# A change to a kernel

A Trainium2 kernel in Tile. Each change is traced through the code before it is run; then its result is given, and at the end why.

## The inputs

From the reference program:

~~~python
D_MODEL = 1024
BATCH = 1
SEQ = 1024
DEPTH = 2
DEC_BATCH = 8
DEC_SEQ = 1
PAST_LEN = 8192
PAGE_SIZE = 128
D_MIX = D_MODEL
D_POOL = D_MIX // 4
POOL_WINDOWS = (2, 4, 8, 16)
POOL_GROUPS = len(POOL_WINDOWS)
POOL_CG = D_POOL // POOL_GROUPS
POOL_BUF = max(POOL_WINDOWS) - 1
HEAD_DIM = 64
D_ATTN = D_MIX // 2
N_HEADS = D_ATTN // HEAD_DIM
N_KV = max(1, N_HEADS // 4)
Q_PER_KV = N_HEADS // N_KV
D_KV = N_KV * HEAD_DIM
WINDOW = 128
BLOCK = 128
ROPE_THETA = 10000.0
QK_EPS = 1e-6
D_RWKV = D_MIX - D_POOL - D_ATTN
RWKV_HEAD = 64
RWKV_HEADS = D_RWKV // RWKV_HEAD
LORA_W = 32
LORA_A = 32
D_SHIFT = 3 * D_RWKV + LORA_W + LORA_A
GN_EPS = 64e-5
NORM_EPS = 1e-6
D_IN = 2 * D_POOL + 2 * D_ATTN + 2 * D_KV + D_SHIFT + D_RWKV
kernel_name = "hymba_pool_swa_rwkv7_step"
_drawn_inputs = setup_inputs
def setup_inputs(seed: int = 0) -> dict:
    key = jax.random.key(seed)
    ks = jax.random.split(key, 32)
    f = jnp.float32
    nrm = lambda kk, shape, sc: jax.random.normal(kk, shape, f) * sc
    uni = lambda kk, shape, lo, hi: jax.random.uniform(kk, shape, f, lo, hi)
    return {
        'x_prompt': nrm(ks[0], (BATCH, SEQ, D_MODEL), 1.0),
        'x_sample': nrm(ks[1], (DEC_BATCH, DEC_SEQ, D_MODEL), 1.0),
        'state_pool': nrm(ks[2], (DEPTH, DEC_BATCH, POOL_BUF, D_POOL), 1.0),
        'cache_swa_k': nrm(ks[3], (DEPTH, DEC_BATCH, WINDOW, N_KV, HEAD_DIM), 1.0),
        'cache_swa_v': nrm(ks[4], (DEPTH, DEC_BATCH, WINDOW, N_KV, HEAD_DIM), 1.0),
        'state_rwkv_shift': nrm(ks[5], (DEPTH, DEC_BATCH, D_SHIFT), 1.0),
        'state_rwkv_wkv': nrm(ks[6], (DEPTH, DEC_BATCH, RWKV_HEADS, RWKV_HEAD, RWKV_HEAD), 0.3),
        'norm_g': 1.0 + nrm(ks[7], (DEPTH, D_MODEL), 0.05),
        'w_in': nrm(ks[8], (DEPTH, D_MODEL, D_IN), D_MODEL ** -0.5),
        'w_out': nrm(ks[9], (DEPTH, D_MIX, D_MODEL), D_MIX ** -0.5),
        'pool_w': nrm(ks[10], (DEPTH, POOL_GROUPS, POOL_CG, POOL_CG), POOL_CG ** -0.5),
        'pool_scale': 1.0 + nrm(ks[11], (DEPTH, D_POOL), 0.1),
        'q_norm_g': 1.0 + nrm(ks[12], (DEPTH, HEAD_DIM), 0.05),
        'k_norm_g': 1.0 + nrm(ks[13], (DEPTH, HEAD_DIM), 0.05),
        'attn_sinks': nrm(ks[14], (DEPTH, N_HEADS), 0.5),
        'rwkv_mu': uni(ks[15], (DEPTH, D_SHIFT), 0.0, 1.0),
        'rwkv_w0': uni(ks[16], (DEPTH, D_RWKV), -5.0, 1.0),
        'rwkv_w_up': nrm(ks[17], (DEPTH, LORA_W, D_RWKV), 0.5 * LORA_W ** -0.5),
        'rwkv_a0': nrm(ks[18], (DEPTH, D_RWKV), 0.5),
        'rwkv_a_up': nrm(ks[19], (DEPTH, LORA_A, D_RWKV), 0.5 * LORA_A ** -0.5),
        'rwkv_k_k': 0.85 + nrm(ks[20], (DEPTH, D_RWKV), 0.05),
        'rwkv_k_a': 1.0 + nrm(ks[21], (DEPTH, D_RWKV), 0.05),
        'rwkv_r_k': nrm(ks[22], (DEPTH, D_RWKV), 0.1),
        'rwkv_ln_g': 1.0 + nrm(ks[23], (DEPTH, D_RWKV), 0.05),
        'rwkv_ln_b': nrm(ks[24], (DEPTH, D_RWKV), 0.02),
    }
def setup_inputs(seed=0):
    import zlib
    import numpy as np
    out = dict(_drawn_inputs(seed))
    spreads = {}
    factors = {'q_norm_g': 8.0, 'attn_sinks': 21.748, 'rwkv_ln_g': 2.802, 'rwkv_ln_b': 7.002}
    for name, (base, spread) in spreads.items():
        noise = np.random.default_rng([zlib.crc32(name.encode()), seed]).standard_normal(out[name].shape)
        drawn = base * np.exp(spread * noise) if base else spread * noise
        out[name] = __import__('jax').numpy.asarray(drawn.astype(out[name].dtype))
    for name, factor in factors.items():
        out[name] = (out[name] * factor).astype(out[name].dtype)
    return out
~~~

## The kernel

This version passes the check below. Parts that the changes do not touch are left out, as marked.

~~~python
import math
from contextlib import ExitStack
import concourse.bass as bass
import concourse.tile as tile
from concourse import mybir
from concourse._compat import with_exitstack
F32 = mybir.dt.float32
F32R = mybir.dt.float32r
I32 = mybir.dt.int32
AF = mybir.ActivationFunctionType
ALU = mybir.AluOpType
AX = mybir.AxisListType
PSUM = bass.MemoryType.PSUM
SEQ = 1024
NB = 8
NT = SEQ + NB
HALF = 512
SPANS = [(0, 520), (520, 512)]
CHUNKS = [[(0, 256), (256, 264)], [(0, 512)]]
CD = math.exp(-0.5)
BIG = 1.0e19
LAT = 1.0
HOP = 1.0
W_DRAM = 6.0
W_MIX = 6.0
W_TOK = 6.0
W_GRAM = 3.0
W_BT = 4.0
W_TRI = 28.0
W_GN = 4.0
W_FIN = 1.0
W_SM = 8.0
W_PM = 1.5
W_POOL = 5.0
DEBUG = True
LN2_20 = float(2.0 ** 20)
C_ID = 0
C_ONE64 = 128
C_SEL = 256
C_GM = 384
C_MC = 512
C_MP = 640
C_SCAN = 768
C_REC = 1024
C_EYE = 1056
C_TI = 1120
C_END = 1376
V_G = 0
V_MU = 8
V_W0 = 15
V_A0 = 17
V_KK = 19
V_KA = 21
V_RK = 23
V_LG = 25
V_LB = 27
V_PS = 29
V_QG = 31
V_KG = 32
V_SK = 33
V_SKS = 41
V_END = 42
IN_TILES = (
# ... lines 64 to 70 left out
def hybrid_step_kernel(ctx: ExitStack, tc: tile.TileContext, I, O):
    nc = tc.nc
    V, S, G, T, D = nc.vector, nc.scalar, nc.gpsimd, nc.tensor, nc.sync
    sb = ctx.enter_context(tc.tile_pool(name="sb", bufs=1))
    pacc = ctx.enter_context(tc.tile_pool(name="pacc", bufs=3, space=PSUM))
    patt = ctx.enter_context(tc.tile_pool(name="patt", bufs=2, space=PSUM))
    prw = ctx.enter_context(tc.tile_pool(name="prw", bufs=1, space=PSUM))
    pch = ctx.enter_context(tc.tile_pool(name="pch", bufs=1, space=PSUM))
# ... lines 79 to 87 left out
    cst = sb.tile([128, C_END], F32, name="cst")
    vec = sb.tile([128, 2, V_END], F32, name="vec")
    D.dma_start(vec, I["vec"])
    ident = cst[:, C_ID:C_ID + 128]
    one64 = cst[:, C_ONE64:C_ONE64 + 128]
# ... lines 93 to 95 left out
    small = sb.tile([128, 4], F32, name="small")
# ... lines 97 to 102 left out
    AR = sb.tile([128, 2, 8, 2, 2, 32], F32, name="AR")
    G.memset(AR.rearrange("p a c y e t -> p (a c y e t)"), 0.0)
    CA = pch.tile([128, 512], F32, name="CA")
    CB = pch.tile([128, 512], F32, name="CB")
    y0 = tc.dram_tile([8, 128, NT], F32, name="y0")
    def t5(name):
        return sb.tile([128, 528], F32, tag="t5", name=name, bufs=5)
    def xk(name):
        return sb.tile([128, 520], F32, tag="xk", name=name, bufs=3)
    def t2(name):
        return sb.tile([128, 256], F32, tag="t2", name=name, bufs=6)
    def accp(name):
        return pacc.tile([128, 512], F32, tag="acc", name=name)
    def attp(name):
        return patt.tile([128, 512], F32, tag="att", name=name)
    def rwp(name):
        return prw.tile([128, 512], F32, tag="rw", name=name)
    def tt(eng, out, a, b, op):
        eng.tensor_tensor(out=out, in0=a, in1=b, op=op)
    def act(out, in_, f, **kw):
        S.activation(out=out, in_=in_, func=f, **kw)
    def rsqrt_to(out, src, scale, eps):
        act(out, src, AF.Ln, scale=scale, bias=eps)
        act(out, out, AF.Exp, scale=-0.5)
    class Stream:
        def __init__(self):
            self.jobs = []
    class Job:
        def __init__(self, gen, at):
            self.gen, self.at, self.done = gen, at, False
    ch_s, rw_s, at_s, fin_s = Stream(), Stream(), Stream(), Stream()
    streams = (ch_s, fin_s, rw_s, at_s)
    pe = [0.0, None]
    def placed(ins, cost):
        if pe[1] is not None:
            tc.add_manual_dep(
                ins.ins, pe[1].name,
                mybir.DependencyInfo(mybir.DependencyClass.NoSync, mybir.DependencyReason.DATA),
                reason="order of the streams",
            )
        pe[1] = ins.ins
        pe[0] += cost / 2400.0
    def mm(out, lhsT, rhs, start=True, stop=True, **kw):
        n = out.free_size()
        if rhs.dtype == F32:
            n = max(64, 4 * n * lhsT.shape[0] // 128)
        placed(T.matmul(out=out, lhsT=lhsT, rhs=rhs, start=start, stop=stop, **kw), n)
    def transpose(out, in_, identity):
        placed(T.transpose(out=out, in_=in_, identity=identity), 2 * out.free_size())
    def spawn(stream, gen, delay=0.0):
        job = Job(gen, pe[0] + delay)
        stream.jobs.append(job)
        return job
    def step(stream):
        job = stream.jobs[0]
        try:
            job.at = pe[0] + LAT * next(job.gen)
        except StopIteration:
            job.done = True
            stream.jobs.pop(0)
    def tick():
        for st in streams:
            while st.jobs and st.jobs[0].at <= pe[0]:
                step(st)
    def need(*jobs):
        for job in jobs:
            while not job.done:
                st = min((st for st in streams if st.jobs), key=lambda st: st.jobs[0].at)
                if DEBUG and st.jobs[0].at > pe[0]:
                    print("wait", round(pe[0], 1), round(st.jobs[0].at - pe[0], 2), job.gen.__name__, st.jobs[0].gen.__name__)
                pe[0] = max(pe[0], st.jobs[0].at)
                step(st)
    def wload_half(src, h):
        st = sb.tile([128, 4, 128], F32, tag="wst", name="wst", bufs=2)
        D.dma_start(st, src[:, 4 * h:4 * h + 4, :])
        hi = sb.tile([128, 4, 128], F32R, tag="wh", name="wh", bufs=3)
        S.copy(out=hi, in_=st)
        lo = sb.tile([128, 4, 128], F32R, tag="wl", name="wl", bufs=3)
        tt(G, lo, st, hi, ALU.subtract)
        return hi, lo
    warm_w = []
    def wload(src):
        if warm_w:
            w = list(warm_w)
            warm_w.clear()
            return w
        return [wload_half(src, h) for h in range(2)]
    def project(w, xs, o, n):
        acc = accp("acc")
        for k in range(8):
            wh, wl = w[k // 4]
            xh, xl = xs[0][k]
            for i, (a, b) in enumerate(((wh, xh), (wh, xl), (wl, xh))):
                mm(
                    out=acc[:, :n], lhsT=a[:, k % 4, :], rhs=b[:, o:o + n],
                    start=(k == 0 and i == 0), stop=(k == 7 and i == 2),
                )
            tick()
        return acc
    def split_pair():
        return (
            sb.tile([128, 520], F32R, tag="hh", name="hh", bufs=10),
            sb.tile([128, 520], F32R, tag="hl", name="hl", bufs=10),
        )
    def make_h(l, H, ss):
# ... lines 208 to 211 left out
        if fresh:
            ss = sb.tile([128, 520], F32, tag="ss", name="ss", bufs=2)
# ... lines 214 to 239 left out
        return out, ss
    def make_scale(ss, o, m, psum):
        ps = psum("pn")
        mm(out=ps[:, :m], lhsT=all1, rhs=ss[:, o:o + m], start=True, stop=True)
        rsqrt_to(ss[:, o:o + m], ps[:, :m], 1.0 / 1024.0, eps_n)
    def scaled(xs, out, acc, o, m):
        tt(V, out, acc[:, :m], xs[1][:, o:o + m], ALU.mult)
    def vc(l, i, rows=slice(0, 128)):
        return vec[rows, l, i:i + 1]
    class Layer:
        pass
    def open_layer(l):
        L = Layer()
        L.l = l
        vd = sb.tile([128, 10], F32, tag="vd", name="vd", bufs=2)
        V.tensor_scalar(out=vd[:, 0:4], in0=vec[:, l, V_W0:V_W0 + 4], scalar1=-1.0, scalar2=None, op0=ALU.mult)
# ... lines 256 to 258 left out
        V.tensor_scalar(out=vd[:, 6:8], in0=vec[:, l, V_KK:V_KK + 2], scalar1=1024.0, scalar2=None, op0=ALU.mult)
        V.tensor_scalar(out=vd[:, 8:9], in0=vec[:, l, V_QG:V_QG + 1], scalar1=0.125, scalar2=None, op0=ALU.mult)
        L.vd = vd
        L.zr = tc.dram_tile([3, 2, 128, SEQ], F32, name=f"zr{l}")
        L.zw = tc.dram_tile([64, SEQ], F32, name=f"zw{l}")
        L.zs = sb.tile([128, 7, 9], F32, tag="zs", name="zs")
        L.S = None
        return L
    def win(l, t):
        return wload(I["w_in"][l, IN_TILES.index(t)])
    def rin_tile(L, H, xs, t):
# ... lines 270 to 287 left out
        else:
            G.tensor_copy(out=L.zs[:, i, 0:1], in_=ev[:, HALF - 1:HALF])
    def tanh_rows(xw, n):
        r = xw[0:32, :n]
        act(r, r, AF.Exp, scale=-2.0)
        V.tensor_scalar(out=r, in0=r, scalar1=BIG, scalar2=None, op0=ALU.min)
        act(r, r, AF.Ln, bias=1.0)
        act(r, r, AF.Exp, scale=-1.0)
        V.tensor_scalar(out=r, in0=r, scalar1=2.0, scalar2=-1.0, op0=ALU.mult, op1=ALU.add)
    def token_terms(L, psum, p, n, xr, xk_, xv, xw, bv, small, wait, out):
        l, vd = L.l, L.vd
        def tmp(name):
            return t2(name)[:, :n] if not small else sb.tile([128, 8], F32, tag="t2s", name=name, bufs=6)
        sq = tmp("sq")
        act(sq, xk_, AF.Square, scale=vc(l, V_KK + p))
        ps = psum[0]("lora")
        for i in range(2):
            mm(
                out=ps[:, i * n:(i + 1) * n], lhsT=L.lw[:, i, p * 128:(p + 1) * 128], rhs=xw[:, :n],
                start=True, stop=True,
            )
        pk = psum[1]("kn")
        mm(out=pk[:, :n], lhsT=one64, rhs=sq, start=True, stop=True)
        if small:
            sa = sb.tile([128, 2, 8], F32, tag="sas", name="sa")
        else:
            sa = sb.tile([128, 2, 256], F32, tag="sa", name="sa")
        act(sa[:, 0, :], ps[:, 0:n], AF.Exp, scale=-1.0, bias=vd[:, p:p + 1])
        act(sa[:, 1, :], ps[:, n:2 * n], AF.Exp, scale=-1.0, bias=vd[:, 2 + p:3 + p])
        V.tensor_scalar(out=sa, in0=sa, scalar1=BIG, scalar2=None, op0=ALU.min)
        act(sa, sa, AF.Ln, bias=1.0)
        act(sa, sa, AF.Exp, scale=-1.0)
        sig, a = sa[:, 0, :], sa[:, 1, :]
        rn = tmp("rn")
        V.tensor_scalar(out=rn, in0=pk[:, :n], scalar1=1.0e-24, scalar2=None, op0=ALU.max)
        act(rn, rn, AF.Ln, scale=LN2_20)
        act(rn, rn, AF.Exp, scale=-0.5)
        k2 = tmp("k2")
        V.tensor_scalar(
            out=k2, in0=a, scalar1=vc(l, V_KA + p), scalar2=vd[:, 4 + p:5 + p], op0=ALU.mult, op1=ALU.add
        )
        tt(V, k2, k2, xk_, ALU.mult)
        rk = tmp("rk")
        V.scalar_tensor_tensor(out=rk, in0=xr, scalar=vc(l, V_RK + p), in1=k2, op0=ALU.mult, op1=ALU.mult)
        kk = tmp("kk")
        V.scalar_tensor_tensor(out=kk, in0=xk_, scalar=vd[:, 6 + p:7 + p], in1=rn, op0=ALU.mult, op1=ALU.mult)
        tt(V, a, a, kk, ALU.mult)
        yield wait
        ps = psum[1]("bonus")
        mm(out=ps[:, :n], lhsT=one64, rhs=rk, start=True, stop=True)
        tt(V, bv, ps[:, :n], xv, ALU.mult)
        out.extend((sig, a, kk, k2))
    def ch8(ap):
        return ap.rearrange("p (c t) -> p c t", t=32)
    def rwkv_prep(L, g, ro, jobs):
        l = L.l
        t0 = 256 * g
        if g == 0:
            L.chained = -1
            L.lw = sb.tile([64, 2, 256], F32, tag="lw", name="lw")
            D.dma_start(L.lw, I["lora"][l])
        wal = sb.tile([64, 257], F32, tag="wal", name="wal")
        if g == 0:
            G.memset(wal[:, 0:1], 0.0)
            D.dma_start(wal[:, 1:257], L.zw[:, 0:256])
        else:
            D.dma_start(wal, L.zw[:, t0 - 1:t0 + 256])
        xw = sb.tile([64, 256], F32, tag="xw", name="xw")
        tt(G, xw, wal[:, 0:256], wal[:, 1:257], ALU.subtract)
        V.scalar_tensor_tensor(
            out=xw, in0=xw, scalar=vc(l, V_MU + 6, slice(0, 64)), in1=wal[:, 1:257], op0=ALU.mult, op1=ALU.add
        )
        tanh_rows(xw, 256)
        R = Layer()
        R.bv = sb.tile([128, 2, 256], F32, tag="bv", name="bv", bufs=2)
        R.pc = sb.tile([128, 2, 8], F32, tag="pc", name="pc", bufs=2)
        xs = []
        for p in range(2):
            zl = sb.tile([128, 3, 257], F32, tag="zl", name="zl")
# ... lines 367 to 371 left out
            x = sb.tile([128, 3, 256], F32, tag="xrkv", name="xrkv", bufs=2)
# ... lines 373 to 380 left out
        for p in range(2):
# ... lines 382 to 398 left out
            if p == 0:
                while g and L.chained < g - 1:
                    yield 0.2
                BK = sb.tile([128, 2, 8, 2, 32], F32, tag="f4", name="BK", bufs=3)
                R.UV = UV = sb.tile([128, 8, 2, 64], F32, tag="f4", name="UV", bufs=3)
                R.GG = GG = sb.tile([128, 8, 2, 2, 32], F32, tag="GG", name="GG")
                R.BT = BT = sb.tile([128, 8, 128], F32, tag="BT", name="BT")
# ... lines 406 to 439 left out
        N = sb.tile([128, 32, 32], F32, tag="f4", name="N", bufs=3)
        Nf = N.rearrange("p s t -> p (s t)")
        D.dma_start(Nf, nd.rearrange("h c s t -> (h c) (s t)").unsqueeze(1).to_broadcast([32, 4, 1024]))
        pr = sb.tile([128, 8, 2, 32], F32, tag="pr", name="pr")
        prf = pr.rearrange("p i s u -> p (i s) u")
        tt(V, prf, N[:, 1::2, :], Nf[:, 1::66].unsqueeze(2).to_broadcast([128, 16, 32]), ALU.mult)
        tt(V, N[:, 0::2, :], N[:, 0::2, :], prf, ALU.add)
        G.memset(Nf[:, 0:1024:33], 1.0)
        X = sb.tile([128, 8, 32], F32, tag="X", name="X")
        G.tensor_copy(out=X.rearrange("p i t -> p (i t)"), in_=cst[:, C_TI:C_TI + 256])
        for s in range(30, -1, -2):
            i0 = s // 4
            ni, nr = 8 - i0, 32 - s
            pr = sb.tile([128, 8, 2, 32], F32, tag="pr", name="pr")
            tt(
                V, pr[:, :ni, :, :nr], X[:, i0:, s:].unsqueeze(2).to_broadcast([128, ni, 2, nr]),
                N[:, s:s + 2, s:].unsqueeze(1).to_broadcast([128, ni, 2, nr]), ALU.mult,
            )
            V.tensor_reduce(out=X[:, i0:, s:s + 2], in_=pr[:, :ni, :, :nr], axis=AX.X, op=ALU.add)
        R.TT = TT = sb.tile([128, 8, 8, 4], F32, tag="TT", name="TT")
# ... lines 460 to 469 left out
        for b in range(2):
            ps = (rwp("bkt") if b == 0 else CB).rearrange("p (c v) -> p c v", c=4)
            for c in range(4):
                for p in range(2):
                    mm(
                        out=ps[64 * p:64 * p + 64, c, :],
                        lhsT=BK[:, p, 4 * b + c].rearrange("p x s -> p (x s)"),
                        rhs=ident, start=True, stop=True,
                    )
            S.copy(out=BT[:, 4 * b:4 * b + 4, :], in_=ps)
    def rwkv_chain(L, g, ro, R):
        l = L.l
        o0 = 256 * (g % 2)
        UV, GG, BT, TT, pc = R.UV, R.GG, R.BT, R.TT, R.pc
        osb = sb.tile([128, 8, 64], F32, tag="osb", name="osb")
        if g == 0:
            s0 = sb.tile([128, 2, 64], F32, tag="S", name="S", bufs=3)
            G.memset(s0, 0.0)
            L.S = s0
        CE = (CA, CB)
        def outputs(c, s0):
            oc = CB[:, 192:256]
            for p in range(2):
                mm(
                    out=oc[64 * p:64 * p + 64], lhsT=AR[:, p, c, 1].rearrange("p e t -> p (e t)"), rhs=s0[:, p, :],
                    start=True, stop=False, skip_group_check=True,
                )
            for p in range(2):
# ... lines 498 to 504 left out
        for c in range(8):
            s0 = L.S
            Y = CA[:, 0:64]
# ... lines 508 to 520 left out
            ys = sb.tile([128, 64], F32, tag="ys", name="ys", bufs=2)
# ... lines 522 to 526 left out
            for e in range(2):
                for p in range(2):
                    h = 2 * p + e
                    mm(
                        out=CE[e][64 * p:64 * p + 32, 64:128],
                        lhsT=TT[32 * h:32 * h + 32, c].rearrange("p i q -> p (i q)"),
                        rhs=ys[32 * h:32 * h + 32, :], start=True, stop=True,
                    )
            with tc.high_priority():
                for p in range(2):
                    rows = slice(64 * p, 64 * p + 32)
                    S.copy(out=UV[rows, c, 0, :], in_=CA[rows, 64:128])
                    V.tensor_copy(out=UV[rows, c, 1, :], in_=CB[rows, 64:128])
            yield HOP
            s1 = sb.tile([128, 2, 64], F32, tag="S", name="S", bufs=3)
            for p in range(2):
                for e in range(2):
                    mm(
                        out=CE[p][64 * e:64 * e + 64, 128:192], lhsT=BT[64 * p:64 * p + 64, c, 64 * e:64 * e + 64],
                        rhs=UV[64 * p:64 * p + 64, c, e, :], start=True, stop=True,
                    )
                with tc.high_priority():
                    V.scalar_tensor_tensor(
                        out=s1[:, p, :], in0=s0[:, p, :], scalar=pc[:, p, c:c + 1], in1=CE[p][:, 128:192],
                        op0=ALU.mult, op1=ALU.add,
                    )
# ... lines 553 to 555 left out
        L.chained = g
        sm = sb.tile([128, 16], F32, tag="gsm", name="gsm")
        V.tensor_reduce(out=sm[:, 0:8], in_=osb, axis=AX.X, op=ALU.add)
        V.tensor_scalar(out=sm[:, 0:8], in0=sm[:, 0:8], scalar1=1.0 / 64, scalar2=None, op0=ALU.mult)
        tt(V, osb, osb, sm[:, 0:8].unsqueeze(2).to_broadcast([128, 8, 64]), ALU.subtract)
        sq = sb.tile([128, 8, 64], F32, tag="pr", name="gsq")
        act(sq, osb, AF.Square)
        V.tensor_reduce(out=sm[:, 8:16], in_=sq, axis=AX.X, op=ALU.add)
# ... lines 564 to 566 left out
        ps = rwp("back").rearrange("p (c a t) -> p c a t", c=8, a=2)
# ... lines 568 to 582 left out
    def rwkv_sample(L, ro):
        l = L.l
        sh = sb.tile([128, 7, 8], F32, tag="sh", name="sh")
# ... lines 586 to 590 left out
        xw = sh[0:64, 6, :]
        tanh_rows(xw, 8)
        tm = sb.tile([128, 8, 2, 8], F32, tag="tm", name="tm")
        for p in range(2):
            yield 6.0
            terms = []
            yield from token_terms(
                L, (attp, attp), p, 8, sh[:, p, :], sh[:, 2 + p, :], sh[:, 4 + p, :], xw, tm[:, 0, p, :], True, 4.0,
                terms,
            )
            sig, kka, kk, k2 = terms
            act(tm[:, 1, p, :], sig, AF.Exp, scale=-CD)
            G.tensor_copy(out=tm[:, 2, p, :], in_=kka)
            G.tensor_copy(out=tm[:, 3, p, :], in_=kk)
            G.tensor_copy(out=tm[:, 4, p, :], in_=k2)
        eb = eye.unsqueeze(1).to_broadcast([128, 8, 64])
        o = sb.tile([128, 2, 8], F32, tag="so", name="so")
        for p in range(2):
            ss = sb.tile([128, 8, 64], F32, tag="pcur", name="ss")
            D.dma_start(ss, I["wkv"][l, :, p])
            pr = sb.tile([128, 8, 64], F32, tag="pprv", name="pr")
            def bc(i):
                return (sh[:, i + p, :] if i in (0, 4) else tm[:, -i, p, :]).unsqueeze(2).to_broadcast([128, 8, 64])
            def summed():
                ps = attp("ssum")
                mm(out=ps, lhsT=one64, rhs=pr.rearrange("p b v -> p (b v)"), start=True, stop=True)
                return ps.rearrange("p (b v) -> p b v", b=8)
            tt(G, pr, ss, bc(-3), ALU.mult)
# ... lines 619 to 623 left out
            tt(V, pr, eb, bc(4), ALU.mult)
            yield 4.0
            ps = summed()
            tt(V, pr, ps, bc(-4), ALU.mult)
            tt(V, ss, ss, pr, ALU.add)
            tt(G, pr, ss, bc(0), ALU.mult)
            yield 4.0
            ps = summed()
            tt(V, pr, ps, eb, ALU.mult)
            V.tensor_reduce(out=o[:, p, :], in_=pr, axis=AX.X, op=ALU.add)
            D.dma_start(O["wkv_s"][l, :, p], ss)
        of = o.rearrange("p a b -> p (a b)")
        t = sb.tile([128, 2, 16], F32, tag="sg", name="sg")
        yield 2.0
        ps = attp("smean")
        mm(out=ps[:, :16], lhsT=one64, rhs=of, start=True, stop=True)
        V.scalar_tensor_tensor(out=of, in0=ps[:, :16], scalar=-1.0 / 64, in1=of, op0=ALU.mult, op1=ALU.add)
        act(t[:, 0, :], of, AF.Square)
        yield 1.5
        ps = attp("svar")
        mm(out=ps[:, :16], lhsT=one64, rhs=t[:, 0, :], start=True, stop=True)
        rsqrt_to(t[:, 1, :], ps[:, :16], 1.0 / 64, eps_g)
        tt(V, of, of, t[:, 1, :], ALU.mult)
# ... lines 647 to 654 left out
    def qk_tile(L, H, xs, t, dst, g):
        w = win(L.l, t)
        c0, n = SPANS[H]
        z = t5("z")[:, :n]
        sq = t5("sq")[:, :n]
        for o, m in CHUNKS[H]:
            acc = project(w, xs, o, m)
            with tc.high_priority():
                scaled(xs, z[:, o:o + m], acc, o, m)
            act(sq[:, o:o + m], z[:, o:o + m], AF.Square)
        def finish():
            yield W_FIN
            for o, m in CHUNKS[H]:
                ps = accp("qn")
                mm(out=ps[:, :m], lhsT=one64, rhs=sq[:, o:o + m], start=True, stop=True)
                rsqrt_to(sq[:, o:o + m], ps[:, :m], 1.0 / 64, eps_n)
            V.scalar_tensor_tensor(out=z, in0=z, scalar=g, in1=sq, op0=ALU.mult, op1=ALU.mult)
            for b in range(4):
                D.dma_start(sq[32 * b:32 * b + 32], z[32 * (b ^ 1):32 * (b ^ 1) + 32])
            rope = sb.tile([128, 2, 520], F32, tag="rope", name="rope")
            D.dma_start(rope[:, :, :n], I["rope"][:, :, c0:c0 + n])
            tt(G, z, z, rope[:, 0, :n], ALU.mult)
            tt(V, sq, sq, rope[:, 1, :n], ALU.mult)
            dst(z, sq)
        return finish
    def k_dst(L, H):
        def put(z, sw):
            if H == 0:
                L.kT = sb.tile([128, SEQ], F32, tag="kT", name="kT")
            tt(V, L.kT[:, HALF * H:HALF * H + HALF], z[:, :HALF], sw[:, :HALF], ALU.add)
            if H == 0:
                L.knew = sb.tile([128, 8], F32, tag="knew", name="knew")
                tt(V, L.knew, z[:, HALF:], sw[:, HALF:], ALU.add)
            else:
                D.dma_start(O["k_p"][L.l], L.kT[:, SEQ - 128:SEQ])
        return put
    def v_tile(L, H, xs):
        w = win(L.l, ("av", 0))
        z = t5("z")
        for o, m in CHUNKS[H]:
            acc = project(w, xs, o, m)
            with tc.high_priority():
                scaled(xs, z[:, o:o + m], acc, o, m)
        def finish():
            yield W_FIN
            if H == 0:
                L.vt = sb.tile([128, 8, 128], F32, tag="vt", name="vt")
            ps = accp("vtr").rearrange("p (b v) -> p b v", b=4)
            for b in range(4):
                transpose(out=ps[:, b, :], in_=z[:, 128 * b:128 * b + 128], identity=ident)
            V.tensor_copy(out=L.vt[:, 4 * H:4 * H + 4, :], in_=ps)
            if H == 0:
                ps = accp("vts")
                transpose(out=ps[:8, :128], in_=z[:, HALF:HALF + 8], identity=ident)
                L.vsm = sb.tile([8, 128], F32, tag="vsm", name="vsm")
                V.tensor_copy(out=L.vsm, in_=ps[:8, :128])
            else:
                D.dma_start(O["v_p"][L.l], L.vt[:, 7, :])
        return finish
    def softmax(s, sink, rows, nh):
        sm = sb.tile([128, 4, 4], F32, tag="asm", name="asm", bufs=2)
        mx, nm, es, su = (sm[:rows, i, :nh] for i in range(4))
        V.tensor_reduce(out=mx, in_=s, axis=AX.X, op=ALU.max)
        tt(V, mx, mx, sink, ALU.max)
        tt(V, es, sink, mx, ALU.subtract)
        V.tensor_scalar(out=nm, in0=mx, scalar1=-1.0, scalar2=None, op0=ALU.mult)
        act(es, es, AF.Exp)
        for i in range(nh):
            act(s[:, i, :], s[:, i, :], AF.Exp, bias=nm[:, i:i + 1], accum_out=su[:, i:i + 1])
        tt(V, su, su, es, ALU.add)
        V.reciprocal(out=su, in_=su)
        tt(V, s, s, su.unsqueeze(2).to_broadcast([rows, nh, 128]), ALU.mult)
    def attn_block(L, q, att, i, jp):
        l = L.l
        q0 = 128 * (i % 4)
        sm = sb.tile([128, 2, 2, 128], F32, tag="sm", name="sm")
        for e in range(2):
            if e:
                yield 0.5
            rows = slice(64 * e, 64 * e + 64)
            ps = attp("ps").rearrange("p (j b k) -> p j b k", j=2, b=2)
            lo = 1 if i == 0 else 0
            for j in range(2):
                mm(
                    out=ps[:, j, lo:, :].rearrange("p b k -> p (b k)"), lhsT=q[rows, 2 * jp + j, q0:q0 + 128],
                    rhs=L.kT[rows, 128 * i - 128 * (1 - lo):128 * i + 128], start=True, stop=True,
                )
            S.copy(out=sm[:, e], in_=ps[:, :, 1, :])
            data = neg.unsqueeze(2).to_broadcast([128, 2, 128]) if i == 0 else ps[:, :, 0, :]
            V.copy_predicated(
                out=sm[:, e], mask=mask_p.bitcast(I32).unsqueeze(1).to_broadcast([128, 2, 128]), data=data
            )
        s4 = sm.rearrange("p e j k -> p (e j) k")
        sk = sb.tile([128, 4], F32, tag="sk", name="sk", bufs=2)
        G.tensor_copy(
            out=sk.rearrange("p (e j) -> p e j", e=2),
            in_=vec[:, l, V_SK:V_SK + 8].rearrange("p (e j) -> p e j", e=2)[:, :, 2 * jp:2 * jp + 2],
        )
        softmax(s4, sk, 128, 4)
        yield W_SM
        ps = attp("pt").rearrange("p (h q) -> p h q", h=4)
        for h in range(4):
            transpose(out=ps[:, h, :], in_=s4[:, h, :], identity=ident)
        pcur = sb.tile([128, 2, 256], F32, tag="pcur", name="pcur")
        tt(
            V, pcur.rearrange("p e (j q) -> p (e j) q", j=2), ps,
            mask_c.unsqueeze(1).to_broadcast([128, 4, 128]), ALU.mult,
        )
        if i:
            pprv = sb.tile([128, 2, 256], F32, tag="pprv", name="pprv")
            tt(
                V, pprv.rearrange("p e (j q) -> p (e j) q", j=2), ps,
                pcur.rearrange("p e (j q) -> p (e j) q", j=2), ALU.subtract,
            )
        yield W_PM
        po = attp("po")
        for e in range(2):
            rows = slice(64 * e, 64 * e + 64)
            mm(out=po[rows, :256], lhsT=L.vt[:, i, rows], rhs=pcur[:, e, :], start=True, stop=(i == 0))
            if i:
                mm(out=po[rows, :256], lhsT=L.vt[:, i - 1, rows], rhs=pprv[:, e, :], start=False, stop=True)
        for j in range(2):
            d = att[2 * jp + j][:, q0:q0 + 128]
            tt(V, d, po[:, 128 * j:128 * j + 128], d, ALU.mult)
        yield 0.5
    def attn_sample(L, q, att):
        l = L.l
        kc = sb.tile([128, 8, 128], F32, tag="rope", name="kc")
        D.dma_start(kc[:, :, 0:127], I["kc"][l])
        V.tensor_copy(out=kc[:, :, 127:128], in_=L.knew.unsqueeze(2))
        D.dma_start(O["k_s"][l], kc)
        qp = sb.tile([128, 512], F32, tag="pcur", name="qp")
        G.memset(qp, 0.0)
        for e in range(2):
            rows = slice(64 * e, 64 * e + 64)
            for j in range(4):
                o = 2 * j + e
                V.tensor_copy(out=qp[rows, o:o + 505:72], in_=q[rows, j, HALF:HALF + 8])
        yield 3.0
        ps = attp("ps")
        for b in range(8):
            mm(
                out=ps[:64, :128], lhsT=qp[:, 64 * b:64 * b + 64], rhs=kc[:, b, :], start=(b == 0), stop=(b == 7)
            )
        s = sb.tile([128, 512], F32, tag="sm", name="s")
        S.copy(out=s[:64, :128], in_=ps[:64, :128])
        softmax(s[:64, :128].unsqueeze(1), vec[:64, l, V_SKS:V_SKS + 1], 64, 1)
        yield 4.0
        ps = attp("pt")
        transpose(out=ps[:, :64], in_=s[:64, :128], identity=ident[:64, :64])
        pt = sb.tile([128, 64], F32, tag="pprv", name="pt")
        V.tensor_copy(out=pt, in_=ps[:, :64])
        vcs = sb.tile([128, 8, 128], F32, tag="rope", name="vcs")
        D.dma_start(vcs[0:127], I["vc"][l])
        D.dma_start(vcs[127:128], L.vsm)
        D.dma_start(O["v_s"][l], vcs)
        yield 3.0
        ps = attp("po")
        for b in range(8):
            mm(
                out=ps[:, 8 * b:8 * b + 8], lhsT=vcs[:, b, :], rhs=pt[:, 8 * b:8 * b + 8], start=True, stop=True
            )
        for e in range(2):
            rows = slice(64 * e, 64 * e + 64)
            for j in range(4):
                d = att[j][rows, HALF:HALF + 8]
                tt(V, d, ps[rows, 2 * j + e:2 * j + e + 57:8], d, ALU.mult)
    def pool_tile(L, H, xs, i, po):
        l = L.l
        w = win(l, ("u", i))
        n = SPANS[H][1]
        m0 = HALF
        u = t5("u")
        for o, m in CHUNKS[H]:
            acc = project(w, xs, o, m)
            with tc.high_priority():
                mv = min(m, m0 - o)
                scaled(xs, u[:, 16 + o:16 + o + mv], acc, o, mv)
# ... lines 833 to 837 left out
        LE = 16 + m0
        if H == 0:
            if i == 0:
                L.uh = sb.tile([128, 2, 16], F32, tag="uh", name="uh")
                L.pw = sb.tile([128, 2, 128], F32, tag="pw", name="pw")
# ... lines 843 to 851 left out
        lo, hi = slice(0, 64), slice(64, 128)
# ... lines 853 to 877 left out
        def finish():
            yield W_POOL
            for o, m in CHUNKS[H]:
                ps = accp("pool")
                mm(out=ps[:, :m], lhsT=L.pw[:, i, :], rhs=pd[:, o:o + m], start=True, stop=True)
                d = po[i][:, o:o + m]
                V.scalar_tensor_tensor(
                    out=d, in0=ps[:, :m], scalar=vc(l, V_PS + i), in1=d, op0=ALU.mult, op1=ALU.mult
                )
        return finish
    def gate_tile(L, H, xs, t, d):
        w = win(L.l, t)
        n = SPANS[H][1]
        e = t5("e")[:, :n]
        for o, m in CHUNKS[H]:
            acc = project(w, xs, o, m)
            with tc.high_priority():
                scaled(xs, d[:, o:o + m], acc, o, m)
        act(e, d[:, :n], AF.Exp, scale=-1.0)
        V.tensor_scalar(out=e, in0=e, scalar1=BIG, scalar2=None, op0=ALU.min)
        act(e, e, AF.Ln, bias=1.0)
        act(e, e, AF.Exp, scale=-1.0)
        tt(G, d[:, :n], d[:, :n], e, ALU.mult)
    fins = []
    def finish_later(gen):
        fins.append(spawn(fin_s, gen()))
    def settle():
        while len(fins) > 1:
            need(fins.pop(0))
    def in_half(L, H, xs, first=None):
        l = L.l
        n = SPANS[H][1]
        jobs = []
        for i, t in enumerate(IN_TILES[:7]):
            settle()
            rin_tile(L, H, xs, t)
            if i == 0 and first is not None:
                first()
        ro = sb.tile([128, 2, 520], F32, tag="ro", name="ro", bufs=2)
        for g in (2 * H, 2 * H + 1):
            jobs.append(spawn(rw_s, rwkv_prep(L, g, ro, jobs), W_DRAM))
        gates = []
        for p in range(2):
            settle()
            gate_tile(L, H, xs, ("rg", p), ro[:, p, :])
            gates.append(p)
        finish_later(qk_tile(L, H, xs, ("ak", 0), k_dst(L, H), vc(l, V_KG)))
        settle()
        finish_later(v_tile(L, H, xs))
        att = [sb.tile([128, 520], F32, tag=f"mx{j}", name=f"mx{j}", bufs=2) for j in range(4)]
        for j in range(4):
            settle()
            gate_tile(L, H, xs, ("ag", j), att[j])
        need(*attn_jobs)
        attn_jobs.clear()
        q = sb.tile([128, 4, 520], F32, tag="q", name="q")
        def put_q(z, sw, j):
            tt(V, q[:, j, :n], z, sw, ALU.add)
        for j in range(4):
            settle()
            finish_later(qk_tile(L, H, xs, ("q", j), lambda z, sw, j=j: put_q(z, sw, j), L.vd[:, 8:9]))
        po = [sb.tile([128, 520], F32, tag=f"mx{4 + i}", name=f"mx{4 + i}", bufs=2) for i in range(2)]
        settle()
        gate_tile(L, H, xs, ("pg", 0), po[0])
        while fins:
            need(fins.pop(0))
        work = [attn_block(L, q, att, i, jp) for i in range(4 * H, 4 * H + 4) for jp in range(2)]
        if H == 0:
            work = [attn_sample(L, q, att)] + work + [rwkv_sample(L, ro)]
        attn_jobs.extend(spawn(at_s, w, 2.0) for w in work)
        jobs.extend(attn_jobs)
        if H == 0:
            L.pst = sb.tile([128, 2, 8, 16], F32, tag="pst", name="pst")
            D.dma_start(L.pst[:, :, :, 0:15], I["pool_s"][l])
        gate_tile(L, H, xs, ("pg", 1), po[1])
        for i in range(2):
            settle()
            finish_later(pool_tile(L, H, xs, i, po))
        jobs.extend(fins)
        if H == 0:
            D.dma_start(O["pool_s"][l], L.pst)
        return po + att + [ro[:, 0, :], ro[:, 1, :]], jobs
    attn_jobs = []
    def need_all(jobs):
        while jobs:
            need(jobs.pop(0))
    def split_mix(H, mix):
        n = SPANS[H][1]
        out = []
        for k in range(8):
            hi, lo = split_pair()
            S.copy(out=hi[:, :n], in_=mix[k][:, :n])
            tt(V, lo[:, :n], mix[k][:, :n], hi[:, :n], ALU.subtract)
            out.append((hi, lo))
        return out, None
    def out_half(l, H, ms):
        last = l == 1
        c0, n = SPANS[H]
        xsrc = I["x"] if l == 0 else y0
        ydst = O["y"] if last else y0
        ss = None if last else sb.tile([128, 520], F32, tag="ss", name="ss", bufs=2)
        for m in range(8):
            settle()
            w = wload(I["w_out"][l, m])
            xr = xk("xr")
            D.dma_start(xr[:, :n], xsrc[m, :, c0:c0 + n])
            for o, k in CHUNKS[H]:
                acc = project(w, ms, o, k)
                with tc.high_priority():
                    tt(V, xr[:, o:o + k], acc[:, :k], xr[:, o:o + k], ALU.add)
            D.dma_start(ydst[m, :, c0:c0 + n], xr[:, :n])
            if not last:
                if m == 0:
                    act(ss[:, :n], xr[:, :n], AF.Square)
                else:
                    sq = t5("sq")[:, :n]
                    act(sq, xr[:, :n], AF.Square)
                    tt(G, ss[:, :n], ss[:, :n], sq, ALU.add)
        return ss
    wz = sb.tile([128, 512], F32, tag="sm", name="wz")
    V.memset(wz, 0.0)
    wp = accp("warm")
    for _ in range(3):
        mm(out=wp, lhsT=wz[:, 0:128], rhs=wz, start=True, stop=True)
    xs = make_h(0, 0, None)
    L0 = open_layer(0)
    m00, j00 = in_half(L0, 0, xs, lambda: D.dma_start(cst, I["cst"]))
    xs = make_h(0, 1, None)
    m01, j01 = in_half(L0, 1, xs)
    need_all(j00)
    ss = out_half(0, 0, split_mix(0, m00))
    xs = make_h(1, 0, ss)
# ... lines 1010 to 1013 left out
    xs = make_h(1, 1, ss)
# ... lines 1015 to 1019 left out
def _consts():
# ... lines 1021 to 1031 left out
    for e in range(2):
        for y in range(2):
# ... lines 1034 to 1036 left out
            c[:, C_GM + 64 * y + 32 * e:C_GM + 64 * y + 32 * e + 32] = m * sign
    c[:, C_MC:C_MC + 128] = (p[:, None] <= p[None, :])
    c[:, C_MP:C_MP + 128] = (p[None, :] > p[:, None])
    c[:, C_SCAN:C_SCAN + 256] = (np.arange(256) % 32 != 0)
    for i in range(2):
        for half in range(2):
            w = (2, 4, 8, 16)[2 * i + half]
            rows = slice(64 * half, 64 * half + 64)
            c[rows, C_REC + 15 * i:C_REC + 15 * i + 15] = (
                np.float32(1.0) / np.minimum(np.arange(15) + 1, w).astype(np.float32)
            )
    c[:, C_EYE:C_EYE + 64] = (p[:, None] % 64 == np.arange(64)[None, :])
    ti = c[:, C_TI:C_TI + 256].reshape(128, 8, 32)
    for q in range(4):
        for i in range(8):
            ti[q::4, i, 4 * i + q] = -1.0
    half = 32
    f = (10000.0 ** (-np.arange(half, dtype=np.float64) / half)).astype(np.float32)
    pos = np.concatenate([np.arange(HALF), np.full(NB, 8192), np.arange(HALF, SEQ)]).astype(np.float32)
    ang = (f[:, None] * pos[None, :]).astype(np.float32)
    cs, sn = np.cos(ang.astype(np.float64)), np.sin(ang.astype(np.float64))
    rope = np.stack([np.concatenate([cs] * 4), np.concatenate([-sn, sn, -sn, sn])], 1).astype(np.float32)
    return c, rope
def _layout(x):
    import numpy as np
    f = np.float32
    cst, rope = _consts()
    d = {"cst": cst, "rope": rope}
    xp = x["x_prompt"][0]
# ... lines 1066 to 1085 left out
    def put(i, a):
        n = a.shape[1] // 128
        vec[:, :, i:i + n] = a.reshape(2, n, 128).transpose(2, 0, 1)
# ... lines 1089 to 1095 left out
    ):
        put(i, x[n])
    vec[:, :, V_QG] = np.concatenate([x["q_norm_g"]] * 2, 1).T
    vec[:, :, V_KG] = np.concatenate([x["k_norm_g"]] * 2, 1).T
    vec[:, :, V_SK:V_SK + 8] = x["attn_sinks"][None]
    sk = x["attn_sinks"].reshape(2, 2, 4).transpose(0, 2, 1).reshape(2, 8)
    vec[:64, :, V_SKS] = np.concatenate([sk] * 8, 1).T
    d["vec"] = vec
    lora = np.zeros((2, 64, 2, 256), f)
    lora[:, :32, 0] = x["rwkv_w_up"]
    lora[:, 32:, 1] = x["rwkv_a_up"]
    d["lora"] = lora
    pw = np.zeros((2, 128, 2, 128), f)
    for g in range(4):
        h = 64 * (g % 2)
        pw[:, h:h + 64, g // 2, h:h + 64] = x["pool_w"][:, g]
    d["pool_w"] = pw
    sh = np.zeros((2, 128, 7, 8), f)
    s = x["state_rwkv_shift"]
    sh[:, :, :6] = s[:, :, :768].reshape(2, 8, 6, 128).transpose(0, 3, 2, 1)
    sh[:, :64, 6] = s[:, :, 768:].transpose(0, 2, 1)
    d["shift"] = sh
    d["wkv"] = x["state_rwkv_wkv"].reshape(2, 8, 2, 2, 64, 64).transpose(0, 3, 5, 2, 1, 4).reshape(2, 128, 2, 8, 64)
    d["kc"] = x["cache_swa_k"][:, :, 1:].reshape(2, 8, 127, 128).transpose(0, 3, 1, 2)
    d["vc"] = x["cache_swa_v"][:, :, 1:].reshape(2, 8, 127, 128).transpose(0, 2, 1, 3)
    d["pool_s"] = x["state_pool"].reshape(2, 8, 15, 2, 128).transpose(0, 4, 3, 1, 2)
    return {k: np.ascontiguousarray(v) for k, v in d.items()}
_OUTS = {
# ... lines 1124 to 1131 left out
    ps = o["pool_s"][..., 1:].transpose(0, 3, 4, 2, 1).reshape(2, 8, 15, 256)
# ... lines 1133 to 1145 left out
    return tuple(np.ascontiguousarray(a) for a in out)
def kernel(**inputs):
# ... lines 1148 to 1155 left out
    I = {
        k: nc.dram_tensor(f"in_{k}_dram", v.shape, _mybir.dt.from_np(v.dtype), kind="ExternalInput").ap()
        for k, v in laid.items()
    }
    O = {
        k: nc.dram_tensor(f"out_{k}_dram", s, F32, kind="ExternalOutput").ap() for k, s in _OUTS.items()
# ... lines 1162 to 1167 left out
~~~

## The check

Each version is built for the chip and then run in the instruction-level simulator with its race detector on. The run must end, and the outputs must be finite and agree with the reference within bounds. A version can fail by a data race, a semaphore race, a deadlock, NaN or inf, wrong values, a read of memory that it has not written, or a refusal by the build. The simulator fills memory that was never written with NaN and refuses most reads of bytes that still belong to an earlier tile. Tile gives a tile its slot at its first write; tiles of one tag take their slots in the order in which the code first writes them, while other ready work may be reordered; a deadlock over slots is found when the kernel is built.

## Change 1, to the kernel above

~~~diff
--- before.py
+++ after.py
@@ -22,14 +22,15 @@
 LAT = 1.0
 HOP = 1.0
 W_DRAM = 6.0
+W_KN = 1.0
 W_MIX = 6.0
 W_TOK = 6.0
 W_GRAM = 3.0
 W_BT = 4.0
 W_TRI = 28.0
-W_GN = 4.0
+W_GN = 8.0
 W_FIN = 1.0
-W_SM = 8.0
+W_SM = 7.0
 W_PM = 1.5
 W_POOL = 5.0
 DEBUG = True
@@ -44,7 +45,7 @@
 C_REC = 1024
 C_EYE = 1056
 C_TI = 1120
-C_END = 1376
+C_END = 1124
 V_G = 0
 V_MU = 8
 V_W0 = 15
@@ -130,8 +131,16 @@
     class Job:
         def __init__(self, gen, at):
             self.gen, self.at, self.done = gen, at, False
-    ch_s, rw_s, at_s, fin_s = Stream(), Stream(), Stream(), Stream()
-    streams = (ch_s, fin_s, rw_s, at_s)
+    ch_s, rw_s, fin_s = Stream(), Stream(), Stream()
+    at_s = (Stream(), Stream())
+    streams = (ch_s, fin_s, rw_s) + at_s
+    held = [False]
+    def hold():
+        while held[0]:
+            yield 0.2
+        held[0] = True
+    def drop():
+        held[0] = False
     pe = [0.0, None]
     def placed(ins, cost):
         if pe[1] is not None:
@@ -300,14 +309,17 @@
             return t2(name)[:, :n] if not small else sb.tile([128, 8], F32, tag="t2s", name=name, bufs=6)
         sq = tmp("sq")
         act(sq, xk_, AF.Square, scale=vc(l, V_KK + p))
+        pk = psum[1]("kn")
+        mm(out=pk[:, :n], lhsT=one64, rhs=sq, start=True, stop=True)
+        rn = tmp("rn")
+        V.tensor_scalar(out=rn, in0=pk[:, :n], scalar1=1.0e-24, scalar2=None, op0=ALU.max)
+        yield W_KN
         ps = psum[0]("lora")
         for i in range(2):
             mm(
-                out=ps[:, i * n:(i + 1) * n], lhsT=L.lw[:, i, p * 128:(p + 1) * 128], rhs=xw[:, :n],
-                start=True, stop=True,
-            )
-        pk = psum[1]("kn")
-        mm(out=pk[:, :n], lhsT=one64, rhs=sq, start=True, stop=True)
+                out=ps[:, i * n:(i + 1) * n], lhsT=L.lw[32 * i:32 * i + 32, p * 128:(p + 1) * 128],
+                rhs=xw[32 * i:32 * i + 32, :n], start=True, stop=True,
+            )
         if small:
             sa = sb.tile([128, 2, 8], F32, tag="sas", name="sa")
         else:
@@ -318,8 +330,6 @@
         act(sa, sa, AF.Ln, bias=1.0)
         act(sa, sa, AF.Exp, scale=-1.0)
         sig, a = sa[:, 0, :], sa[:, 1, :]
-        rn = tmp("rn")
-        V.tensor_scalar(out=rn, in0=pk[:, :n], scalar1=1.0e-24, scalar2=None, op0=ALU.max)
         act(rn, rn, AF.Ln, scale=LN2_20)
         act(rn, rn, AF.Exp, scale=-0.5)
         k2 = tmp("k2")
@@ -344,7 +354,7 @@
         t0 = 256 * g
         if g == 0:
             L.chained = -1
-            L.lw = sb.tile([64, 2, 256], F32, tag="lw", name="lw")
+            L.lw = sb.tile([64, 256], F32, tag="lw", name="lw")
             D.dma_start(L.lw, I["lora"][l])
         wal = sb.tile([64, 257], F32, tag="wal", name="wal")
         if g == 0:
@@ -446,7 +456,12 @@
         tt(V, N[:, 0::2, :], N[:, 0::2, :], prf, ALU.add)
         G.memset(Nf[:, 0:1024:33], 1.0)
         X = sb.tile([128, 8, 32], F32, tag="X", name="X")
-        G.tensor_copy(out=X.rearrange("p i t -> p (i t)"), in_=cst[:, C_TI:C_TI + 256])
+        G.memset(X, 0.0)
+        G.tensor_copy(
+            out=X.rearrange("p i t -> p (i t)")[:, 0:252].rearrange("p (i t) -> p i t", t=36)[:, :, 0:4],
+            in_=cst[:, C_TI:C_TI + 4].unsqueeze(1).to_broadcast([128, 7, 4]),
+        )
+        G.tensor_copy(out=X[:, 7, 28:32], in_=cst[:, C_TI:C_TI + 4])
         for s in range(30, -1, -2):
             i0 = s // 4
             ni, nr = 8 - i0, 32 - s
@@ -603,6 +618,7 @@
             G.tensor_copy(out=tm[:, 2, p, :], in_=kka)
             G.tensor_copy(out=tm[:, 3, p, :], in_=kk)
             G.tensor_copy(out=tm[:, 4, p, :], in_=k2)
+        yield from hold()
         eb = eye.unsqueeze(1).to_broadcast([128, 8, 64])
         o = sb.tile([128, 2, 8], F32, tag="so", name="so")
         for p in range(2):
@@ -632,6 +648,7 @@
             tt(V, pr, ps, eb, ALU.mult)
             V.tensor_reduce(out=o[:, p, :], in_=pr, axis=AX.X, op=ALU.add)
             D.dma_start(O["wkv_s"][l, :, p], ss)
+        drop()
         of = o.rearrange("p a b -> p (a b)")
         t = sb.tile([128, 2, 16], F32, tag="sg", name="sg")
         yield 2.0
@@ -727,7 +744,7 @@
     def attn_block(L, q, att, i, jp):
         l = L.l
         q0 = 128 * (i % 4)
-        sm = sb.tile([128, 2, 2, 128], F32, tag="sm", name="sm")
+        sm = sb.tile([128, 2, 2, 128], F32, tag=f"sm{jp}", name="sm")
         for e in range(2):
             if e:
                 yield 0.5
@@ -752,6 +769,7 @@
         )
         softmax(s4, sk, 128, 4)
         yield W_SM
+        yield from hold()
         ps = attp("pt").rearrange("p (h q) -> p h q", h=4)
         for h in range(4):
             transpose(out=ps[:, h, :], in_=s4[:, h, :], identity=ident)
@@ -776,9 +794,11 @@
         for j in range(2):
             d = att[2 * jp + j][:, q0:q0 + 128]
             tt(V, d, po[:, 128 * j:128 * j + 128], d, ALU.mult)
-        yield 0.5
+        drop()
+        yield 0.2
     def attn_sample(L, q, att):
         l = L.l
+        yield from hold()
         kc = sb.tile([128, 8, 128], F32, tag="rope", name="kc")
         D.dma_start(kc[:, :, 0:127], I["kc"][l])
         V.tensor_copy(out=kc[:, :, 127:128], in_=L.knew.unsqueeze(2))
@@ -796,7 +816,7 @@
             mm(
                 out=ps[:64, :128], lhsT=qp[:, 64 * b:64 * b + 64], rhs=kc[:, b, :], start=(b == 0), stop=(b == 7)
             )
-        s = sb.tile([128, 512], F32, tag="sm", name="s")
+        s = sb.tile([128, 512], F32, tag="sm0", name="s")
         S.copy(out=s[:64, :128], in_=ps[:64, :128])
         softmax(s[:64, :128].unsqueeze(1), vec[:64, l, V_SKS:V_SKS + 1], 64, 1)
         yield 4.0
@@ -819,6 +839,7 @@
             for j in range(4):
                 d = att[j][rows, HALF:HALF + 8]
                 tt(V, d, ps[rows, 2 * j + e:2 * j + e + 57:8], d, ALU.mult)
+        drop()
     def pool_tile(L, H, xs, i, po):
         l = L.l
         w = win(l, ("u", i))
@@ -916,36 +937,33 @@
         ro = sb.tile([128, 2, 520], F32, tag="ro", name="ro", bufs=2)
         for g in (2 * H, 2 * H + 1):
             jobs.append(spawn(rw_s, rwkv_prep(L, g, ro, jobs), W_DRAM))
-        gates = []
-        for p in range(2):
-            settle()
-            gate_tile(L, H, xs, ("rg", p), ro[:, p, :])
-            gates.append(p)
+        settle()
         finish_later(qk_tile(L, H, xs, ("ak", 0), k_dst(L, H), vc(l, V_KG)))
         settle()
         finish_later(v_tile(L, H, xs))
         att = [sb.tile([128, 520], F32, tag=f"mx{j}", name=f"mx{j}", bufs=2) for j in range(4)]
-        for j in range(4):
-            settle()
-            gate_tile(L, H, xs, ("ag", j), att[j])
-        need(*attn_jobs)
-        attn_jobs.clear()
+        need_all(attn_jobs)
         q = sb.tile([128, 4, 520], F32, tag="q", name="q")
         def put_q(z, sw, j):
             tt(V, q[:, j, :n], z, sw, ALU.add)
-        for j in range(4):
-            settle()
-            finish_later(qk_tile(L, H, xs, ("q", j), lambda z, sw, j=j: put_q(z, sw, j), L.vd[:, 8:9]))
+        for jp in range(2):
+            for j in (2 * jp, 2 * jp + 1):
+                settle()
+                gate_tile(L, H, xs, ("ag", j), att[j])
+            for j in (2 * jp, 2 * jp + 1):
+                settle()
+                finish_later(qk_tile(L, H, xs, ("q", j), lambda z, sw, j=j: put_q(z, sw, j), L.vd[:, 8:9]))
+            gate_tile(L, H, xs, ("rg", jp), ro[:, jp, :])
+            need_all(fins)
+            for i in range(4 * H, 4 * H + 4):
+                attn_jobs.append(spawn(at_s[jp], attn_block(L, q, att, i, jp), 2.0))
+        if H == 0:
+            attn_jobs.append(spawn(at_s[0], attn_sample(L, q, att), 2.0))
+            jobs.append(spawn(at_s[0], rwkv_sample(L, ro), 2.0))
+        jobs.extend(attn_jobs)
         po = [sb.tile([128, 520], F32, tag=f"mx{4 + i}", name=f"mx{4 + i}", bufs=2) for i in range(2)]
         settle()
         gate_tile(L, H, xs, ("pg", 0), po[0])
-        while fins:
-            need(fins.pop(0))
-        work = [attn_block(L, q, att, i, jp) for i in range(4 * H, 4 * H + 4) for jp in range(2)]
-        if H == 0:
-            work = [attn_sample(L, q, att)] + work + [rwkv_sample(L, ro)]
-        attn_jobs.extend(spawn(at_s, w, 2.0) for w in work)
-        jobs.extend(attn_jobs)
         if H == 0:
             L.pst = sb.tile([128, 2, 8, 16], F32, tag="pst", name="pst")
             D.dma_start(L.pst[:, :, :, 0:15], I["pool_s"][l])
@@ -966,8 +984,9 @@
         out = []
         for k in range(8):
             hi, lo = split_pair()
-            S.copy(out=hi[:, :n], in_=mix[k][:, :n])
-            tt(V, lo[:, :n], mix[k][:, :n], hi[:, :n], ALU.subtract)
+            with tc.high_priority():
+                S.copy(out=hi[:, :n], in_=mix[k][:, :n])
+                tt(V, lo[:, :n], mix[k][:, :n], hi[:, :n], ALU.subtract)
             out.append((hi, lo))
         return out, None
     def out_half(l, H, ms):
@@ -994,7 +1013,7 @@
                     act(sq, xr[:, :n], AF.Square)
                     tt(G, ss[:, :n], ss[:, :n], sq, ALU.add)
         return ss
-    wz = sb.tile([128, 512], F32, tag="sm", name="wz")
+    wz = sb.tile([128, 512], F32, tag="sm0", name="wz")
     V.memset(wz, 0.0)
     wp = accp("warm")
     for _ in range(3):
@@ -1046,10 +1065,7 @@
                 np.float32(1.0) / np.minimum(np.arange(15) + 1, w).astype(np.float32)
             )
     c[:, C_EYE:C_EYE + 64] = (p[:, None] % 64 == np.arange(64)[None, :])
-    ti = c[:, C_TI:C_TI + 256].reshape(128, 8, 32)
-    for q in range(4):
-        for i in range(8):
-            ti[q::4, i, 4 * i + q] = -1.0
+    c[:, C_TI:C_TI + 4] = -1.0 * (p[:, None] % 4 == np.arange(4)[None, :])
     half = 32
     f = (10000.0 ** (-np.arange(half, dtype=np.float64) / half)).astype(np.float32)
     pos = np.concatenate([np.arange(HALF), np.full(NB, 8192), np.arange(HALF, SEQ)]).astype(np.float32)
@@ -1101,10 +1117,7 @@
     sk = x["attn_sinks"].reshape(2, 2, 4).transpose(0, 2, 1).reshape(2, 8)
     vec[:64, :, V_SKS] = np.concatenate([sk] * 8, 1).T
     d["vec"] = vec
-    lora = np.zeros((2, 64, 2, 256), f)
-    lora[:, :32, 0] = x["rwkv_w_up"]
-    lora[:, 32:, 1] = x["rwkv_a_up"]
-    d["lora"] = lora
+    d["lora"] = np.concatenate([x["rwkv_w_up"], x["rwkv_a_up"]], 1)
     pw = np.zeros((2, 128, 2, 128), f)
     for g in range(4):
         h = 64 * (g % 2)
~~~

### Trace

1. The hunks, in order.
- Constants: `W_KN` new, `W_GN` and `W_SM` changed; `C_END` 1376 to 1124 shrinks `cst`.
- Streams: `at_s` becomes two streams; `hold()` and `drop()` are a trace-time lock.
- `token_terms`: the "kn" matmul and the `max` into `rn` move ahead of a new `yield W_KN`; the two "lora" matmuls now take `L.lw[32*i:32*i+32]` and `xw[32*i:32*i+32]`, both into `ps`.
- `L.lw` becomes [64, 256].
- `X` is built from a memset and two GpSimd copies of `cst[:, C_TI:C_TI+4]`.
- `rwkv_sample`: hold and drop around the use of tags "pcur" and "pprv".
- `attn_block`: tag `sm{jp}`; hold before "pt", drop at the end.
- `attn_sample`: hold throughout, tag "sm0"; it shares "rope".
- `in_half`: gates, q tiles and spawns reordered.
- `split_mix`: priority only. `wz`: tag "sm0".
- `_consts`: four columns at `C_TI`. `_layout`: `lora` concatenated.

2. Lora values. `rwkv_w_up` and `rwkv_a_up` are each [2, 32, 256]; concatenation on axis 1 gives [2, 64, 256], matching `L.lw` per layer. For i=0, rows 0:32 of `lw` (w_up) contract with `xw[0:32]`, the tanh rows. For i=1, rows 32:64 (a_up) contract with `xw[32:64]`. The old form added 32 zero rows to each product, so the sums are equal. Both operands start at partition 0 or at partition 32, which are legal tile rows.

3. Lora placement. Before, both matmuls had K=64 from partition 0, so one row tile. Now matmul 0 has K=32 at row tile (0, 0) and matmul 1 has K=32 at row tile (32, 0). Both have M=128, so both write all four quadrants. The destination is `ps = psum[0]("lora")`, a [128, 512] fp32 tile, 2048 bytes per partition, one bank.
- Prompt, n=256: columns 0:256 and 256:512.
- Sample, n=8, through `attp`: columns 0:8 and 8:16.

Do two row tiles write one bank at once? The Trainium skill, "PSUM — Partial Sum Buffer", states that different row tiles may not access one bank together, that software must synchronise them, and that two such TensorE writes into one bank and quadrant raise the collision error at four or more columns. Disjoint columns do not help.

4. What separates the two matmuls? `mm` calls `placed`, which adds only a `DependencyClass.NoSync` edge. That fixes queue order and carries no semaphore. There is no `yield` and no `tick()` inside `for i in range(2)`, so they are adjacent on TensorE. Tile gives two TensorE instructions queue order only. The Trainium skill, "TensorE: Matmul & The Clock Gate", shows matmuls in distinct row groups running concurrently, starting about 4 ns apart. The chain code keeps to the rule: `CE[e]` sends rows 32h for e=0 to `CA` and for e=1 to `CB`, and `CE[p]` splits `BT[64*p...]` over two banks. Printed code also has same-bank cases with two row positions. In `CE[e]` for p=0 and p=1 the output partitions differ (0:32 and 64:96), so the quadrants are disjoint. In `attn_block` each `e` takes its own `attp("ps")`. The lora pair shares both bank and quadrants, and nothing in the printed lines orders completion. This conflict arises at the first `token_terms` call, g=0, p=0.

5. PSUM order in `token_terms`. The call in `rwkv_prep` is left out, so its `psum` pair is unseen. If both entries are `rwp` (one slot), "kn" is written, read by the `max` into `rn`, and then "lora" takes the slot, which is sound. In the sample path, "kn" has its only reader emitted before `yield W_KN`. "lora" is read by both `act` lines before `yield wait`. No slot is held across a yield.

6. `t2` slots, six of them: sq, rn, k2, rk, kk, five per call as before. `rn` is now first written before the yield and still before k2. Tags "t2s" and "sas" belong to `rwkv_sample` alone.

7. `X`. Old content: `ti[q::4, i, 4i+q] = -1`, flat index 32i+4i+q = 36i+q. New content: the view of 252 = 7×36 columns writes 36i+0..3 for i=0..6, that is 0..3, then 108..111 at i=3 and 216..219 at i=6. `X[:, 7, 28:32]` is flat 252..255. The values are -1 where p%4 equals the column, and -0.0 elsewhere. The memset covers the rest. `C_TI+4` = 1124 = `C_END`, so the read is in bounds, and all operands are SBUF, legal for GpSimd.

8. Two attention streams and "att" (two slots). The score tile "ps" is read by `S.copy` and `copy_predicated` before any yield. "pt" is read into `pcur` and `pprv` before `yield W_PM`, and "po" is read before `drop()`. In `rwkv_sample`, lines 619 to 623 are left out; the printed `summed()` results are read before the next yield. `pcur` and `pprv` (one slot each) are live across yields only under the lock, in all three users.

9. Lock progress. A holder is always the head of its stream. Waiters yield 0.2, and `need` advances `pe[0]` to the smallest `at`, so the holder is stepped. `attn_sample` reaches `drop()` without waiting on another job.

10. `asm` and `sk` have two slots and are finished inside one step. "sm0" is used only by `at_s[0]` and `wz`, in series; `wz` is done after the warm-up matmuls.

11. "rope" is held by `kc` and `vcs` across yields. `attn_sample` is spawned after `need_all(fins)`. The next `qk_tile` finish, "ak" of half 1, is spawned before `need_all(attn_jobs)`. It could in principle be traced between `kc`'s write and its matmuls and close a slot cycle. Seven `rin_tile` projections lie in between, and whether `attn_sample` ends in that time depends on trace timing not settled here. This remains possible, not shown.

12. `q` and gates. Blocks with jp=0 read `q[:, 0:2]` and `att[0:2]`, all written before the spawn through `need_all(fins)`. `attn_sample` reads all four after jp=1.

13. The "rg" gate moves later. `ro[:, 0]` is now written after 13 projections' worth of earlier work less the reorder: ak, av, two ag and two q come first. `ro[:, 1]` comes five tiles after that. The readers in `rwkv_chain` (lines 568 to 582) are left out. The chain of g=0 follows prep delays of 6, 28 and more trace units, so an early read of `ro` is possible but not shown. `rwkv_sample` is spawned after both gates.

14. Space per partition: `cst` saves 252×4 = 1008 bytes, `lw` saves 1024, and "sm1" adds 2048. The net growth is 16 bytes before padding, and the total cannot be formed from the printed lines.

15. Weighing. The same-bank write by two row tiles in steps 3 and 4 is present on every schedule and comes at the first RWKV group. The "rope" cycle, the early `ro` read and a space refusal are only possible. The remaining doubt is whether the conflict is reported as a race or refused at build. The forecast is a PSUM bank conflict between the two lora matmuls.

Verdict before the run: it fails with a data race (chance of passing: 17 in 100).

### Result

The version failed with a data race.

~~~text
PsumBankConflict: PSUM bank conflict (core 0): PE WRITE(lora_877) and the earlier PE WRITE(lora_877) both use PSUM bank 5, partitions 0-31, and nothing orders them: the earlier instruction is PE instruction #458 and engine PE is only synchronized with PE instructions through #449. PSUM collision: two Tensor Engine matmuls from different row tiles (stationary operands at SBUF partitions 0 and 32, tiling mode 32x128) write the same PSUM bank quadrant (partitions 0-127 and 0-127) without ordering. The PE array runs different row tiles of one tiling mode concurrently; on trn2 this is NRT error 1004 (PSUM_COLLISION) at 4 or more fp32 columns per matmul and silently wrong sums at 1-2 columns.
Prior Instruction I-878 :  PE Matmult wait:S[DVE_49]>=65 out=[dt.float32@lora_877_set:[[512, 128], [1, 256]]] in=[dt.float32@xw_740_set:[[256, 32], [1, 256]], dt.float32@lw_735_set:[[256, 32], [1, 128]]] start_tensor_calc=True stop_tensor_calc=True tile_size=(32, 128) tile_position=(0, 0) 
Current Instruction I-879 :  PE Matmult out=[dt.float32@lora_877_set+256:[[512, 128], [1, 256]]] in=[dt.float32@xw_740_set+8192:[[256, 32], [1, 256]], dt.float32@lw_735_set+8192:[[256, 32], [1, 128]]] start_tensor_calc=True stop_tensor_calc=True tile_size=(32, 128) tile_position=(32, 0)  update:S[PE_49]+=2
~~~

## Trying a fix

Step 4 found it. I-878 is the `i` = 0 matmul at tile_position (0, 0), and I-879 the `i` = 1 matmul at (32, 0); both write `lora_877`, bank 5, with no wait between them. Each product needs its own `psum[0]` tile, evacuated before the next is allocated, so `L.lw` keeps its compact form.

~~~diff
--- before.py
+++ after.py
@@ -315,16 +315,15 @@
         V.tensor_scalar(out=rn, in0=pk[:, :n], scalar1=1.0e-24, scalar2=None, op0=ALU.max)
         yield W_KN
-        ps = psum[0]("lora")
-        for i in range(2):
-            mm(
-                out=ps[:, i * n:(i + 1) * n], lhsT=L.lw[32 * i:32 * i + 32, p * 128:(p + 1) * 128],
-                rhs=xw[32 * i:32 * i + 32, :n], start=True, stop=True,
-            )
         if small:
             sa = sb.tile([128, 2, 8], F32, tag="sas", name="sa")
         else:
             sa = sb.tile([128, 2, 256], F32, tag="sa", name="sa")
-        act(sa[:, 0, :], ps[:, 0:n], AF.Exp, scale=-1.0, bias=vd[:, p:p + 1])
-        act(sa[:, 1, :], ps[:, n:2 * n], AF.Exp, scale=-1.0, bias=vd[:, 2 + p:3 + p])
+        for i in range(2):
+            ps = psum[0]("lora")
+            mm(
+                out=ps[:, :n], lhsT=L.lw[32 * i:32 * i + 32, p * 128:(p + 1) * 128],
+                rhs=xw[32 * i:32 * i + 32, :n], start=True, stop=True,
+            )
+            act(sa[:, i, :], ps[:, :n], AF.Exp, scale=-1.0, bias=vd[:, 2 * i + p:2 * i + p + 1])
         V.tensor_scalar(out=sa, in0=sa, scalar1=BIG, scalar2=None, op0=ALU.min)
         act(sa, sa, AF.Ln, bias=1.0)
~~~

Two live tiles have different banks. If the second tile reuses the slot, its matmul waits for the `act` that read the first product, and that `act` waited for the first matmul. No tile crosses a yield, and SBUF use is unchanged. The `bias` columns remain `p` and `2 + p`. The left-out `psum` pair, the "rope" overlap, an early read of `ro` and the space total remain risks, so a pass is likely but not certain. Chance of passing: 71 in 100.

The patched version passed the check.

The run confirms that the conflict is gone; the patched version was not run on a chip. The patch cures the fault and keeps the compact `L.lw`. If the left-out `psum` pair has one slot, it gives up the overlap of the two matmuls. "Each product needs its own `psum[0]` tile" is too strong: one row tile for both would also do. "No tile crosses a yield" holds for the PSUM tiles only: in SBUF, `rn` crosses `yield W_KN` and `sa` crosses `yield wait`. No other printed place needs mending.

## Why change 1 failed

The deciding rule: different row tiles of one tiling mode may not write one bank and quadrant together, even at disjoint columns. It stands in the Trainium skill, "PSUM — Partial Sum Buffer". Before the change both matmuls contracted 64 rows from partition 0 on one row tile, where queue order suffices. A chip would be harmed: at 256 columns per matmul, above the threshold of 4, error 1004 follows (not run on a chip).

The trace in hindsight. Steps 3 and 4 decided it. One false count, in step 13: "`ro[:, 0]` is now written after 13 projections' worth of earlier work less the reorder"; the count is 13 with nothing subtracted (seven `rin_tile`, ak, av, two ag, two q). Step 15's doubt is settled: the build accepted the kernel and the simulator reported the conflict, so no slot cycle over "rope" was found at build (step 11) and space sufficed (step 14). The patched version keeps the late "rg" gate and passed, so step 13's early read did not occur there. Steps 5, 8 and 13 rested on left-out lines.

To carry over. When a change narrows matmul operands to slices that start at different partitions, such as 0 and 32, check whether neighbouring matmuls then write the same PSUM bank and quadrant from different row tiles. Disjoint columns and queue order do not separate them.
